# A change to a kernel

A Trainium2 kernel in raw Bass. Each change is traced through the code before it is run; then its result is given, and at the end why.

## The inputs

From the reference program:

~~~python
D_MODEL = 1024
BATCH = 1
SEQ = 128
DEPTH = 2
DEC_BATCH = 1
DEC_SEQ = 512
PAST_LEN = 256
GRID_W = 64
N_HEADS_A = 4
HEAD_DIM_A = 64
A_QK = N_HEADS_A * HEAD_DIM_A
A_V = N_HEADS_A * 2 * HEAD_DIM_A
D_INNER_B = D_MODEL // 2
HEAD_DIM_B = 64
N_HEADS_B = D_INNER_B // HEAD_DIM_B
N_GROUPS_B = 2
D_STATE = 128
D_CONV = 5
CONV_DIM_B = D_INNER_B + 2 * N_GROUPS_B * D_STATE
CHUNK = 128
W_IN0 = 4 * A_QK + A_V + D_INNER_B + CONV_DIM_B + 2 * N_HEADS_B
POOL_WINDOWS = (2, 4, 8, 16)
N_POOL_GROUPS = 4
POOL_GROUP_DIM = D_MODEL // N_POOL_GROUPS
D_FF = 4 * D_MODEL
N_MOD = 6
ROPE_BASE = 10000.0
LN_EPS = 1e-5
ALPHA = (2 * DEPTH) ** 0.25
BETA = (8 * DEPTH) ** -0.25
kernel_name = "diffattn_ssd_pool_prefix_dit_step"
~~~

The reference program's inputs, by name, type and shape:

~~~text
x_prompt: float32 [1, 128, 1024]
x_sample: float32 [1, 512, 1024]
cache_k_l0: float32 [1, 256, 2, 4, 64]
cache_v_l0: float32 [1, 256, 4, 128]
state_ssm_l0: float32 [1, 2, 8, 64, 128]
c: float32 [1, 1024]
c_ctx: float32 [1024]
w_mod_l0: float32 [1024, 6144]
b_mod_l0: float32 [6144]
w_in_l0: float32 [1024, 3088]
conv_w_l0: float32 [5, 1024]
conv_b_l0: float32 [1024]
a_log_l0: float32 [2, 8]
dt_bias_l0: float32 [2, 8]
d_skip_l0: float32 [8]
ssm_norm_w_l0: float32 [512]
lam_q1_l0: float32 [64]
lam_k1_l0: float32 [64]
lam_q2_l0: float32 [64]
lam_k2_l0: float32 [64]
subln_w_l0: float32 [128]
w_out_l0: float32 [1024, 1024]
ln1_g_l0: float32 [1024]
ln1_b_l0: float32 [1024]
w_up_l0: float32 [1024, 4096]
w_down_l0: float32 [4096, 1024]
ln2_g_l0: float32 [1024]
ln2_b_l0: float32 [1024]
w_mod_l1: float32 [1024, 6144]
b_mod_l1: float32 [6144]
w_in_l1: float32 [1024, 1024]
pool_w_l1: float32 [4, 256, 256]
pool_scale_l1: float32 [1024]
w_out_l1: float32 [1024, 1024]
ln1_g_l1: float32 [1024]
ln1_b_l1: float32 [1024]
w_up_l1: float32 [1024, 4096]
w_down_l1: float32 [4096, 1024]
ln2_g_l1: float32 [1024]
ln2_b_l1: float32 [1024]
~~~

## The kernel

This version passes the check below. Parts that the changes do not touch are left out, as marked.

~~~python
import math
from contextlib import ExitStack
import numpy as np
import concourse.bass as bass
from concourse import mybir
F32 = mybir.dt.float32
F32R = mybir.dt.float32r
ALU = mybir.AluOpType
ACT = mybir.ActivationFunctionType
AX = mybir.AxisListType
P = 128
D = 1024
KT = D // P
# ... lines 14 to 18 left out
BW = 256
BLK = KT * BW
# ... lines 21 to 42 left out
def shape_tables():
# ... lines 44 to 60 left out
    for g, w in enumerate(POOL_W):
        for pos, _, n in SEG:
            tt = np.arange(n)
            lo, hi = np.clip(tt - w // 2, 0, n), np.clip(tt + w - w // 2, 0, n)
            icnt[g, pos:pos + n] = np.float32(w) / (hi - lo).astype(np.float32)
    return (np.ascontiguousarray(head), np.ascontiguousarray(ssd),
            np.ascontiguousarray(rope.astype(np.float32)), icnt)
def weight_stream():
    s = []
    for q in range(4):
        s += [("mod", 0, q), ("mod", 0, 4 + q)]
        if q < 2:
            s += [("in", 0, C_XBC + BW * q)]
    s += [("in", 0, C_XBC + BW * j) for j in (2, 3)]
    s += [("in", 0, c) for c in (C_V, C_V + BW, 0, BW, 2 * BW)]
    mods = [(0, b) for b in list(range(8, 12)) + list(range(12, 20))]
    mods += [(1, b) for b in list(range(0, 8)) + list(range(12, 20))] + [(0, b) for b in range(20, 24)]
    for c, n in ((3 * BW, 2), (C_Z, 3), (C_Z + BW, 2)):
# ... lines 79 to 81 left out
    for layer in range(2):
        if layer == 1:
            s += [("mod", 1, 8), ("in", 1, 0), ("mod", 1, 9)] + [("in", 1, BW * j) for j in range(1, 4)] + [("pool", 1, 0)]
# ... lines 85 to 95 left out
def build(nc, A, O):
    S = weight_stream()
    NS = len(S)
# ... lines 99 to 109 left out
    w_k = [k for k in range(NS) if S[k][0] != "mod"]
    W_OUT = [w_ord[next(k for k in range(NS) if S[k][:2] == ("out", l))] for l in range(2)]
# ... lines 112 to 116 left out
    with ctx:
# ... lines 118 to 151 left out
        modrow = at("modrow", 203.6875, [P, 3, BW])
# ... lines 153 to 237 left out
        ps = ctx.enter_context(nc.psum_tensor("ps", [P, 8 * 512], F32))
        def bank(b, lo=0, hi=512):
            return ps[:, b * 512 + lo:b * 512 + hi]
# ... lines 241 to 244 left out
        mod_main, mod_row, mod_tr, mod_out = sem("mod_main"), sem("mod_row"), sem("mod_tr"), sem("mod_out")
# ... lines 246 to 287 left out
        acc_ok = sem("acc_ok")
# ... lines 289 to 297 left out
        u_mm, u_ev, pl_f, pl_hi, pl_lo, px_mm, px_f, px_hi, px_lo = (sem(n) for n in
            ("u_mm", "u_ev", "pl_f", "pl_hi", "pl_lo", "px_mm", "px_f", "px_hi", "px_lo"))
# ... lines 300 to 302 left out
        (x_prompt, x_sample, cache_k, cache_v, state_ssm, c_in, c_ctx) = (
            A[n] for n in ("x_prompt", "x_sample", "cache_k_l0", "cache_v_l0", "state_ssm_l0", "c", "c_ctx"))
        y_prompt, y_sample, new_k, new_v, new_ssm = O
        LAST = [(0, 0), (0, 1), (1, 0), (1, 1), (0, 2), (1, 2), (0, 3), (0, 4), (1, 3), (1, 4)]
        OUT_BANK = [4, 5, 6, 7, 3]
        TURN = (((0, 1), (2, 4), (0, 1), (5, 6), (7, 4)), ((0, 1), (2, 3), (0, 1), (4, 5), (6, 7)))
        TURN_AT = ((1, 2), (1, 2), (1, 2))
        LAST_BANK = [6, 4, 7, 5, 6, 7, 4, 5, 6, 7]
        LAST_FREE = [67, 69, 68, 70, 71, 73, 72, 74, 75, 76]
        FIRST = [(n, hf) for hf in range(2) for n in range(4)]
        def mlp_steps(eng):
            seq = [("up", 0), ("up", 1)]
            for c in range(NCHUNK - 1):
                seq += [("up", 2 * c + 2), ("up", 2 * c + 3), ("down", 2 * c), ("down", 2 * c + 1)]
            seq += [("down", 2 * NCHUNK - 2), ("down", 2 * NCHUNK - 1)]
            for kind, n in seq[2:PRE]:
                yield kind, n, None
            with eng.Fori(0, 2) as i:
                for kind, n in seq[PRE:PRE + BODY]:
                    yield kind, n, i
            for kind, n in seq[PRE + 2 * BODY:-2]:
                yield kind, n, None
        SITES = 32
        M_TAIL = 8 + SITES
# ... lines 327 to 333 stand in the diff
                return ATT_SLOT[k]
            if k in OUT_SLOT:
                return OUT_SLOT[k]
            return k % RING0 if k < FIRST_K else k % 2
        def raw_block(k):
            if k >= FIRST_K and raw_slot(k) == 2:
                return raw_pool[:] if k in OUT_SLOT else raw_att[:]
            if k in ATT_SLOT and raw_slot(k) > 2:
                return raw_split[raw_slot(k) - 3][:]
            if k in OUT_SLOT and raw_slot(k) > 2:
                return raw_gate[raw_slot(k) - 3][:]
            return raw[:, raw_slot(k), :] if raw_slot(k) < 2 else raw_more[:, raw_slot(k) - 2, :]
        def raw_before(k):
            same = [j for j in range(k) if raw_slot(j) == raw_slot(k)]
            return same[-1] if same else -1
        def raw_ready(eng, k, i=None):
            v_ = 16 * sum(raw_slot(j) == raw_slot(k) for j in range(k + 1))
            eng.wait_ge(raw_ld[raw_slot(k)], v_ if i is None else i * 64 + v_)
        def lin(v_, per, i):
            return v_ if i is None else i * per + v_
        K_UP = [next(k for k in range(NS) if S[k][:2] == ("up", l)) for l in range(2)]
        def read_by_pe(w):
            kind, layer, i = S[w_k[w]]
            if kind == "in":
# ... lines 358 to 360 left out
            if kind == "out":
                return out_mm, OUTS * layer + (5, 10, 10 + LAST.index((0, 4)) + 1, 20)[w - W_OUT[layer]], 0
# ... lines 363 to 366 left out
            if i >= 14:
                return dn_mm, DOWNS * layer + 70 + LAST.index((i - 14, 4)) + 1, 0
            return dn_mm, DOWNS * layer + 5 * i + 5, 20
        PRE, BODY = 10, 8
        NPROD, NCOMB = 7, 7
        SU, NS_UP, CONV_UP = 4, 12, 8
        OUTS, UPS, DOWNS = 4 * NT, CONV_UP + NS_UP * NPROD, 16 * NT
        PAR = [w % 2 for w in W_UP]
        PIECES = ((0,), (1, 2), (3,), (4,), (5,), (6,))
        def strassen(w):
            kind, _, n = S[w_k[w]]
            return kind == "up" and n >= SU
        def ring(w):
            kind, layer, _ = S[w_k[w]]
# ... lines 381 to 383 left out
            if w in W_OUT:
# ... lines 385 to 389 left out
        for w in range(nw):
            FREE.append([])
            for g, its in enumerate(ring(w)):
                need = {}
                for pos in its:
# ... lines 395 to 397 left out
                    if strassen(pw):
                        _, layer, n = S[w_k[pw]]
# ... lines 400 to 410 left out
        def at_ring(buf, its, cols=None):
            lo = its[0] % 4 * 512
            return buf[:, its[0] // 4, lo:lo + 512 * len(its)]
        def piece(w, g):
            k = w_k[w]
            r = raw_block(k)
            if not strassen(w):
                n = BLK // len(ring(w))
                return r[:, g * n:(g + 1) * n]
            r = r.rearrange("p (k n) -> p k n", n=BW)
            if g in (1, 4):
                return sb[:, 0:2, :] if g == 1 else sb[:, 2, :]
            return (r[:, 0:4, 0:P], None, r[:, 0:4, P:BW], r[:, 4:8, 0:P], None, r[:, 4:8, P:BW])[g]
        def ring_piece(buf, w, g):
            ap = at_ring(buf, ring(w)[g])
            if strassen(w) and g != 4:
                return ap.rearrange("p (k n) -> p k n", n=512 if g == 1 else P)
            return ap
        def sums_of(layer, u):
            return 4 * (NS_UP * layer + u - SU)
        SKIP = 17
        M_MIX = 8
        GATE_SUM, GATE_TURN = (9, 14, 16, 18), (10, 15, 17, 19)
        AFTER_SUM, AFTER_TURN = M_MIX + 10 + 12, M_MIX + 10 + 14
        ROWS_OF_GATE = (M_MIX + 4, M_TAIL, M_TAIL + 4, M_TAIL + 8)
        ROWS_OF_VECS = M_TAIL - 4
        def rows_stored(eng, m):
            for n in range(3):
# ... lines 439 to 446 stand in the diff
            if j % 3 == 2:
                return A["gate_parts"][GATES.index((layer, j)), :, :, cols]
            return A["vec_parts"][VECS.index((layer, j // 3 * 3)), :, j % 3, :, cols]
        block = ctx.enter_context(nc.Block())
        @block.sync
        def _(sp):
            def load(k, i=None):
                if k == THIRD_K:
                    sp.wait_ge(ib_mm, 8 * NT)
                if k == POOL_K + 1:
# ... lines 457 to 463 stand in the diff
                    sp.wait_ge(mod_main, m_ord[j] + 1)
                elif j >= 0:
                    sp.wait_ge(lo_done, lin(OPS[w_ord[j] + 1], PER, i))
                kind, layer, n = S[k]
                if kind == "up":
                    c0 = n * BW if i is None else bass.ds(i * (4 * BW) + n * BW, BW)
                    src = A[f"w_up_l{layer}"][:, slice(c0, c0 + BW) if i is None else c0]
                elif kind == "down":
                    r0 = (n // 2) * CHUNK
                    rows = slice(r0, r0 + CHUNK) if i is None else bass.ds(i * (2 * CHUNK) + r0, CHUNK)
                    src = A[f"w_down_l{layer}"][rows, (n % 2) * 512:(n % 2) * 512 + 512]
                elif kind == "out":
                    src = A[f"w_out_l{layer}"][(n % 2) * 512:(n % 2) * 512 + 512, (n // 2) * 512:(n // 2) * 512 + 512]
                elif kind == "pool":
                    src = A["pool_w_l1"].rearrange("g k n -> (g k) n")
                elif kind == "mod":
                    src = A[f"w_mod_l{layer}"][:, n * BW:(n + 1) * BW]
                else:
                    src = A[f"w_{kind}_l{layer}"][:, n:n + BW]
                src = src.rearrange("(k p) n -> p k n", p=P)
                sp.dma_start(raw_block(k).rearrange("p (k n) -> p k n", n=src.shape[2]), src) \
                    .then_inc(raw_ld[raw_slot(k)], 16)
            sp.dma_start(head[:], A["t_head"]).then_inc(ld_head, 16)
            sp.dma_start(vec_rows[0:8, 0, :], A["c"].rearrange("a (k p) -> (a k) p", p=P)).then_inc(ld_vec, 16)
# ... lines 488 to 514 left out
        def _(pool):
# ... lines 516 to 529 left out
            pool.wait_ge(mod_main, M_MIX)
# ... lines 531 to 643 left out
            pool.wait_ge(mod_main, M_TAIL + 2)
# ... lines 645 to 660 left out
        def _(pe):
# ... lines 662 to 670 left out
            def half_still(out, w_of, a_of, hf, nk):
                for k in range(nk):
                    for still, part in ((0, 0), (0, 1), (1, 0)):
                        mm = pe.matmul(out, w_of(still, k), a_of(part, k, hf),
                                       start=(k == 0 and part == 0 and still == 0),
                                       stop=(k == nk - 1 and still == 1))
                return mm
            def tokens_still(out, a_of, w_of, nk, first=True, last=True):
                for k in range(nk):
                    for still, part in ((0, 0), (0, 1), (1, 0)):
                        mm = pe.matmul(out, a_of(still, k), w_of(part, k),
                                       start=(first and k == 0 and part == 0 and still == 0),
                                       stop=(last and k == nk - 1 and still == 1))
                return mm
            def w_cols(w, row, lo, n):
                return lambda part, k: WP[part][:, w % 2, k * row + lo:k * row + lo + n]
            def h_cols(buf, k0=0):
                return lambda part, k, hf: buf[part][:, k0 + k, hf * HALF:(hf + 1) * HALF]
            def h_tile(buf, t, k0=0):
                return lambda part, k: buf[part][:, k0 + k, t * P:(t + 1) * P]
            def mod_product(m):
                raw_ready(pe, mod_k[m])
                if m < M_MIX:
                    lo = 6 * 512
# ... lines 695 to 701 stand in the diff
                    if m == AFTER_TURN:
                        pe.wait_ge(gate_cp, 1)
                for k in range(KT):
                    g = k % 4
                    mm = pe.matmul(ps[32 * g:32 * g + 32, lo:lo + BW], cpad[:, k, :],
                                   raw_block(mod_k[m])[:, k * BW:(k + 1) * BW], start=(k < 4), stop=(k >= 4))
                mm.then_inc(mod_main, 1)
            def mod_turn(m):
                pe.wait_ge(mod_row, m + 1)
                if m >= 1:
                    pe.wait_ge(mod_out, m)
                for n in range(2):
                    mm = pe.transpose(bank(7, n * P, (n + 1) * P), modrow[:, m % 3, n * P:(n + 1) * P], ident)
                mm.then_inc(mod_tr, 1)
            def gate_sum(n, slot, b, lo):
                pe.wait_ge(gate_rows_ld, 16 * (n + 1))
                pe.matmul(bank(b, lo, lo + 16), sum_rows[slot][0:64], sum16[0:64], start=True, stop=True).then_inc(mod_tr, 1)
            def gate_turn(n, b, lo):
                pe.wait_ge(mod_out, M_MIX + n + 1)
                pe.transpose(ps[0:16, b * 512 + lo:b * 512 + lo + P], gateT[:], ident).then_inc(mod_tr, 1)
            pe.wait_ge(ld_head, 16)
            pe.wait_ge(ld_vec, 16 * 7)
            pe.transpose(bank(6, 0, 72), vec_rows[0:72, 0, :], ident[0:72, 0:72])
            pe.transpose(bank(6, 128, 224), vec_rows[0:96, 2, :], ident[0:96, 0:96]).then_inc(vec_tr, 1)
# ... lines 726 to 736 left out
            def conv_in(f, ks):
# ... lines 738 to 740 left out
                return weights_still((bank(b, 0, HALF), bank(b + 1, 0, HALF)), w_cols(f // 2, BW, (f % 2) * P, P),
                                     h_cols(HP), KT, ks)
            mod_product(0)
            mod_product(1)
            mod_turn(0)
            mod_turn(1)
            mod_product(2)
            mod_product(3)
# ... lines 749 to 752 left out
            mod_product(4)
            conv_in(0, (2, 3))
            mod_product(5)
# ... lines 756 to 758 left out
            mod_product(6)
            conv_in(2, (0, 1, 2, 3))
            mod_product(7)
# ... lines 762 to 771 left out
            pe.wait_ge(mod_row, M_MIX)
            pe.wait_ge(mod_out, M_MIX)
# ... lines 774 to 786 left out
            def project_in(g):
# ... lines 788 to 796 left out
                tokens_still(bank(4 + g % 2, 0, BW), h_tile(HP, t), w_cols(4 + ib, BW, 0, BW), KT).then_inc(ib_mm, 1)
# ... lines 798 to 816 left out
            def chunk_sums():
                pe.wait_ge(dt_ok, 1)
                pe.wait_ge(mask_ok, 1)
                pe.wait_ge(mod_out, M_MIX)
# ... lines 821 to 836 left out
            todo = [M_MIX]
            def site_product():
                if todo[0] < M_MIX + SITES:
                    mod_product(todo[0])
# ... lines 841 to 1025 left out
                    if a < NA + 2:
                        turn_y(2 * (a - NA) + 1)
            def turn(i, t):
                pe.wait_ge(ln_n, NT * i + t + 1)
                if t in (2, 4):
                    pe.wait_ge(ln_ma, NT * i + t // 2)
                if t == 1 and i != 1:
                    pe.wait_ge(gate_cp, i + 2)
                if t == 0 and i == 2:
                    pe.wait_ge(gate_cp, 3)
                if t == 3 and i == 1:
                    pe.wait_ge(mod_row, M_TAIL + 2)
                for f in range(KT):
                    mm = pe.transpose(bank(TURN[i % 2][t][f // 4], (f % 4) * P, (f % 4 + 1) * P), x[:, t, f * P:(f + 1) * P],
                                      ident)
                mm.then_inc(ln_tr, 1)
            def project_out(layer):
                half = (4, 0) if layer == 0 else (0, 4)
                if layer == 0:
                    turn_o(0)
                    turn_o(1)
                if layer == 0:
                    pe.wait_ge(mod_row, M_TAIL)
                    pe.wait_ge(gate_cp, 1)
                for j in range(2):
# ... lines 1051 to 1058 stand in the diff
                                pe.wait_ge(pt_ev, NA)
                                pe.wait_ge(my_lo, 5)
                                pe.wait_ge(o_ev, NT)
                        if layer == 0 and j == 1:
                            pe.wait_ge(mix_lo, t + 1)
                        if layer == 1 and (j, t) == (0, 2):
                            pe.wait_ge(mod_row, 48)
                        tokens_still(bank(OUT_BANK[t]), h_tile(HP, t, half[j]), w_cols(w, 512, 0, 512), 4, j == 0, j == 1) \
                            .then_inc(out_mm, 1)
# ... lines 1068 to 1073 stand in the diff
                if layer == 0:
                    pe.wait_ge(vec_rows_ld, 16 * 3)
                    for n in range(3):
                        pe.matmul(bank(2, 32 * n, 32 * n + 32), sum_rows[n][:], sum32, start=True, stop=True) \
                            .then_inc(mod_tr, 1)
                gate_sum(2 * layer + 1, (3, 1)[layer], 2, 96)
                for n, (j, t) in enumerate(LAST):
                    if n == 2:
                        gate_turn(2 * layer + 1, 2, 128)
                    w = W_OUT[layer] + 2 + j
                    if t == 0:
                        pe.wait_ge(lo_done, OPS[w + 1])
                    if j == 0:
                        pe.wait_ge(out_ev, 2 * NT * layer + t + 1)
                    tokens_still(bank(OUT_BANK[t]), h_tile(HP, t, half[j]), w_cols(w, 512, 0, 512), 4, j == 0, j == 1) \
                        .then_inc(out_mm, 1)
                    last_turns(2 * layer, n)
            def last_turns(i, n):
                if n == LAST.index((1, 2)):
                    turn(i, 0)
                if n == LAST.index((0, 3)):
                    turn(i, 1)
                if n == LAST.index((0, 4)):
                    turn(i, 2)
            def last_down(layer):
                for n, (j, t) in enumerate(LAST):
                    d = 14 + j
                    w = w_ord[S.index(("down", layer, d))]
                    if t == 0:
                        pe.wait_ge(lo_done, OPS[w + 1])
                    if n == 0:
                        pe.wait_ge(sq_lo, 4 * NCHUNK * layer + 4 * NCHUNK)
                    pe.wait_ge(acc_ok, DOWNS * layer + LAST_FREE[n])
                    tokens_still(bank(LAST_BANK[n]), h_tile(UP_, t, 4), w_cols(w, 512, 0, 512), 4).then_inc(dn_mm, 1)
# ... lines 1108 to 1115 stand in the diff
                    if f % 2 == 0:
                        pe.wait_ge(lo_done, OPS[w + f // 2 + 1])
                    if n == 0:
                        pe.wait_ge(ln_lo, NT * i + 3)
                    if n == 4:
                        pe.wait_ge(ln_lo, NT * i + 5)
                    half_still(bank(4 * hf + f, 0, HALF), w_cols(w + f // 2, BW, (f % 2) * P, P), h_cols(HP), hf, KT) \
                        .then_inc(half1 if hf else half0, 1)
                    if n == TURN_AT[i][0]:
                        turn(i, 3)
                    if n == TURN_AT[i][1]:
                        turn(i, 4)
            def product(b, w, item, moving):
                pos = (item + 4 * (S[w_k[w]][1] and PAR[1] or PAR[0])) % 8
                for k in range(4):
                    for still, part in ((0, 0), (0, 1), (1, 0)):
                        lo = pos % 4 * 512 + k * P
                        mm = pe.matmul(bank(b, 0, HALF), WP[still][:, pos // 4, lo:lo + P], moving(part, k),
                                       start=(k == 0 and still == 0 and part == 0), stop=(k == 3 and still == 1))
                return mm
            def h_part(k0, hf):
                return lambda part, k: HP[part][:, k0 + k, hf * HALF:(hf + 1) * HALF]
            def t_part(k0, hf, low):
                return lambda part, k: low[:, k, :] if part else thi[:, k0 + k, hf * HALF:(hf + 1) * HALF]
# ... lines 1140 to 1142 left out
            def up(layer, u, i=None):
                w = w_ord[S.index(("up", layer, u))]
                if u < SU:
                    pe.wait_ge(lo_done, OPS[w + 1])
                    for m in range(2):
# ... lines 1148 to 1150 left out
                        weights_still((bank(b, 0, HALF), bank(b + 1, 0, HALF)), w_cols(w, BW, m * P, P),
# ... lines 1152 to 1168 left out
            def down(layer, d, i=None):
# ... lines 1170 to 1173 left out
                for t in range(NT):
                    g = 5 * d + t
                    if g >= 4:
                        pe.wait_ge(acc_ok, DOWNS * layer + lin(g - 3, 20, i))
                    tokens_still(bank(4 + g % 4), h_tile(UP_, t, 4 * (c % 2)), w_cols(w, 512, 0, 512), 4) \
                        .then_inc(dn_mm, 1)
            def mlp(layer):
                first_units(2 * layer, W_UP[layer], half_mm, up_mm)
                for kind, n, i in mlp_steps(pe):
                    (up if kind == "up" else down)(layer, n, i)
                last_down(layer)
            project_out(0)
            mlp(0)
            first_units(1, W_IN1, half_mm, u_mm)
            for jb in range(2, 4):
                w = W_IN1 + jb
                pe.wait_ge(lo_done, OPS[w + 1])
                for m in range(2):
                    f = 2 * jb + m
                    pe.wait_ge(u_ev, 1 if f == 4 else f - 1)
                    b = 2 * (f % 2)
                    weights_still((bank(b, 0, HALF), bank(b + 1, 0, HALF)), w_cols(w, BW, m * P, P), h_cols(HP), KT) \
                        .then_inc(u_mm, 1)
            w = W_IN1 + 4
            pe.wait_ge(lo_done, OPS[w + 1])
            for f in range(KT):
# ... lines 1200 to 1215 stand in the diff
        def _(act):
            def split_hi(w, i=None, ops=None):
                _, layer, u = S[w_k[w]]
                raw_ready(act, w_k[w], i)
                for g in ops or range(len(ring(w))):
                    for s_, val, per in FREE[w][g]:
                        act.wait_ge(s_, lin(val, per, i))
                    if strassen(w) and g in (1, 2, 4):
# ... lines 1224 to 1230 stand in the diff
                elif m >= 3:
                    act.wait_ge(mod_tr, m - 2)
                act.activation(modrow[:, m % 3, :], ps[:, lo:lo + BW], ACT.Copy).then_inc(mod_row, 1)
            def store_rows(m):
                act.wait_ge(mod_row, m + 1)
                for c in range(2):
                    act.dma_start(stored_at(m)[:, c], modrow[c:128:32, m % 3, :]).then_inc(row_st[m % 3], 16)
            def copy_gate(n, b, lo):
                act.wait_ge(mod_tr, GATE_TURN[n])
                if n >= 1:
                    act.wait_ge(gate_out, 16 * n)
                act.activation(gate_row[0:16], ps[0:16, b * 512 + lo:b * 512 + lo + P], ACT.Copy).then_inc(gate_cp, 1)
            def store_gate(n):
                act.wait_ge(gate_cp, n + 1)
                act.dma_start(A["gate_sums"][n], gate_row[0:16]).then_inc(gate_out, 16)
            def six(b, cols):
                return ps[:, b * 512:b * 512 + cols]
            for t in range(NT):
                src = x_sample[0, t * P:(t + 1) * P, :] if t < LAT else x_prompt[0]
                act.dma_start(x[:, t, :], src).then_inc(x_ld[t], 16)
            for n, name in enumerate(("ln1_g_l0", "ln1_b_l0", "ln2_g_l0", "ln2_b_l0", "ln1_g_l1", "ln1_b_l1")):
                act.dma_start(vec_rows[8 * n:8 * n + 8, 1, :], A[name].rearrange("(k p) -> k p", p=P)).then_inc(ld_ln, 16)
            act.wait_ge(vec_cp, 1)
            act.activation(thc[:, 0, :], vecT[:, 0:16], ACT.Tanh, scale=0.5).then_inc(small_act, 1)
            act.wait_ge(lam_s, 2)
            act.activation(lexp, lsum, ACT.Exp).then_inc(small_act, 1)
# ... lines 1257 to 1260 left out
            for q in range(4):
                mod_rows(2 * q)
                mod_rows(2 * q + 1)
# ... lines 1264 to 1266 left out
                if q < 2:
                    split_hi(q)
# ... lines 1269 to 1278 left out
            for jb in range(4):
                for m in range(2):
# ... lines 1281 to 1290 left out
                    if m == 1 and jb < 3:
                        split_hi(jb + 2)
                    if f >= 1:
                        conv_tanh(f - 1)
            def evac_v(g):
                ib, t = g // NT, g % NT
                act.wait_ge(ib_mm, g + 1)
                act.activation(v[:, 2 + t, ib * BW:(ib + 1) * BW], bank(4 + g % 2, 0, BW), ACT.Copy).then_inc(v_ev, 1)
# ... lines 1299 to 1319 left out
            todo = [M_MIX, M_MIX]
            def site_rows():
                if todo[0] < M_MIX + SITES:
                    mod_rows(todo[0])
                    todo[0] += 1
            def site_store():
                if todo[1] < todo[0]:
                    store_rows(todo[1])
                    todo[1] += 1
            def tanh_z(g):
# ... lines 1330 to 1332 left out
                act.activation(zth[:, g % 2, :], bank(4 + g % 2, 0, BW), ACT.Tanh, scale=0.5).then_inc(ib_z, 1)
# ... lines 1334 to 1336 left out
            for g in range(2 * NT):
                if g % NT == 0:
                    split_hi(5 + g // NT)
# ... lines 1340 to 1355 left out
            for g in range(2 * NT, 4 * NT):
                if g % NT == 0:
                    split_hi(5 + g // NT)
# ... lines 1359 to 1367 left out
            for j in range(2 * NT):
# ... lines 1369 to 1374 left out
                if j in (2, 8):
                    split_hi(9 + j // 8)
# ... lines 1377 to 1381 left out
            for j in range(2 * NT + 1, 4 * NT):
# ... lines 1383 to 1388 left out
                if j == 13:
                    split_hi(11)
# ... lines 1391 to 1433 left out
            for a in range(NA + 5):
# ... lines 1435 to 1449 left out
                if SKIP - 4 <= a < SKIP:
                    split_hi(W_OUT[0], None, (a - SKIP + 4,))
# ... lines 1452 to 1470 left out
            def affine(i, t):
                if i == 2 and t == 0:
                    act.wait_ge(lo_done, OPS[W_OUT[1] + 4])
# ... lines 1474 to 1483 left out
            def last_norms(i, w):
# ... lines 1485 to 1489 left out
                split_hi(w)
                affine(i, 2)
                split_hi(w + 1)
                if i == 1:
                    mod_rows(M_TAIL)
                    mod_rows(M_TAIL + 1)
# ... lines 1496 to 1526 left out
            def high_u(layer, u, m, i=None):
                n, c = 2 * u + m, u // 2
                act.wait_ge(sq_f[layer], lin(32 * layer + n + 1, 8, i))
                if c >= 2:
                    act.wait_ge(dn_mm, DOWNS * layer + lin(10 * (c - 1), 20, i))
                act.activation(uhi[:, 4 * (c % 2) + n % 4, :], quad[u % 2][m], ACT.Copy).then_inc(sq_hi, 1)
            def mlp(layer):
                for n, (f, hf) in enumerate(FIRST):
                    first_relu(layer, f, hf)
                    if n == 5:
                        split_hi(W_UP[layer] + 2)
                late = False
                for kind, n, i in mlp_steps(act):
                    w = w_ord[S.index((kind, layer, n))]
                    if kind == "down":
                        split_hi(w + 1, i, (0, 1, 2) if strassen(w + 1) else None)
                        late = True
                        continue
                    if n < SU:
                        split_hi(w + 1)
# ... lines 1547 to 1552 left out
                    if late:
                        split_hi(w, i, (3, 4, 5))
                        late = False
                    first_quad(layer, n, i)
                    if strassen(w + 1):
                        split_hi(w + 1, i, (0, 1, 2, 3, 4))
                        high_u(layer, n, 0, i)
                        split_hi(w + 1, i, (5,))
                    else:
                        split_hi(w + 1, i)
                        high_u(layer, n, 0, i)
                    high_u(layer, n, 1, i)
                split_hi(w_ord[S.index(("down", layer, 15))])
            def pool_high(f):
                act.wait_ge(pl_f, f + 1)
                w2 = POOL_W[f // 2] // 2
                pos, t0, cnt = SEG[0]
                act.activation(uhi[:, f, t0:t0 + cnt], pb[:, f % 3, pos - w2:pos - w2 + cnt], ACT.Copy)
                pos, t0, cnt = SEG[1]
                act.activation(uhi[:, f, t0:t0 + cnt], pb[:, f % 3, pos - w2:pos - w2 + cnt], ACT.Copy).then_inc(pl_hi, 1)
            act.wait_ge(mod_main, M_TAIL)
            for j in range(1, 4):
                split_hi(W_OUT[0] + j)
# ... lines 1576 to 1580 left out
            store_rows(M_TAIL)
            store_rows(M_TAIL + 1)
            def evac_u(f, hf):
                if hf == 0:
                    if f < 4:
                        act.wait_ge(half_mm, 4 + f + 1)
                    else:
                        act.wait_ge(u_mm, f + 1)
                    if f == 0:
                        act.wait_ge(zeros, 4)
                    if f >= 2:
                        act.wait_ge(pl_f, f - 1)
                    act.activation(ub[:, f % 2, 8:8 + HALF], bank(f if f < 4 else 2 * (f % 2), 0, HALF), ACT.Copy)
                    return
                b = 4 + f if f < 4 else 2 * (f % 2) + 1
                act.wait_ge(u_mm, f + 1)
                act.activation(ub[:, f % 2, 8 + HALF:520], bank(b, 0, 512 - HALF), ACT.Copy)
                act.activation(ub[:, f % 2, 536:664], bank(b, 512 - HALF, HALF), ACT.Copy).then_inc(u_ev, 1)
            for f, hf in ((0, 0), (1, 0), (0, 1), (1, 1)):
                evac_u(f, hf)
            split_hi(W_IN1 + 2)
            pool_high(0)
            for f in range(2, KT):
                evac_u(f, 0)
                evac_u(f, 1)
# ... lines 1606 to 1612 stand in the diff
                    act.wait_ge(px_lo, f - 1)
                r = tmp[:, f % 2, 0:TOK]
                act.activation(r.rearrange("p (b n) -> p b n", b=2), two(2 * (f % 2)), ACT.Copy,
# ... lines 1616 to 1631 stand in the diff
            split_hi(W_OUT[1] + 2)
            split_hi(W_OUT[1] + 3)
            copy_gate(3, 2, 128)
            store_gate(3)
            last_norms(2, W_UP[1])
            mlp(1)
            def moments(t):
                act.wait_ge(x_sum, t + 1)
                act.activation(tmp[:, 0, :], x[:, t, :], ACT.Copy, accum_out=lnmv[:, t, 0:1]).then_inc(x_mean, 1)
                act.wait_ge(x_mean, 3 * t + 1)
                act.activation(lnve[:, t, 0:1], lnmv[:, t, 0:1], ACT.Copy, scale=-1.0 / D).then_inc(x_mean, 1)
                act.wait_ge(x_mean, 3 * t + 2)
                act.activation(tmp[:, 1, :], x[:, t, :], ACT.Square, bias=lnve[:, t, 0:1],
                               accum_out=lnve[:, t, 1:2]).then_inc(x_mean, 1)
            for t in range(LAT):
                moments(t)
        @block.vector
        def _(dve):
            vn = [0]
            def mark(ins):
                ins.then_inc(vs, 1)
                vn[0] += 1
            def settle():
                dve.wait_ge(vs, vn[0])
            def split_lo(w, i=None, ops=None):
                for g in ops or range(len(ring(w))):
                    dve.wait_ge(hi_done, lin(OPS[w] + g + 1, PER, i))
                    dve.tensor_tensor(ring_piece(wlo, w, g), piece(w, g), ring_piece(whi, w, g).bitcast(F32),
                                      ALU.subtract).then_inc(lo_done, 1)
# ... lines 1661 to 1679 left out
            def gate_bias(n, b, lo):
                layer, j = GATES[n]
                dve.wait_ge(mod_tr, GATE_SUM[n])
                dve.tensor_tensor(gateT[:].rearrange("p (c f) -> p c f", c=2),
                                  bank(b, lo, lo + 16).rearrange("p (c f) -> p c f", c=2),
# ... lines 1685 to 1716 left out
            for q in range(4):
# ... lines 1718 to 1720 left out
                for f in (2 * q, 2 * q + 1):
                    for c, (lo, hi) in enumerate(((0, 512), (512, TOK))):
                        ins = dve.tensor_scalar(xT[:, f, lo:hi], xT[:, f, lo:hi], modT[:, 0, 1, f, c:c + 1],
# ... lines 1724 to 1727 left out
                if q < 2:
                    split_lo(q)
# ... lines 1730 to 1751 left out
            for jb in range(4):
                for m in range(2):
                    f = 2 * jb + m
                    if m == 1 and jb < 3:
                        split_lo(jb + 2)
# ... lines 1757 to 1759 left out
            split_lo(5)
# ... lines 1761 to 1777 left out
            split_lo(6)
# ... lines 1779 to 1813 left out
            def evac_in(g):
                n, blk, t = g - 2 * NT, g // NT - 2, g % NT
                src = bank(4 + g % 2, 0, BW)
# ... lines 1817 to 1852 left out
            def evac_z(g):
                t, half = g % NT, g // NT - 6
                dve.wait_ge(ib_z, g - 6 * NT + 1)
                dve.scalar_tensor_tensor(zs[:, t, half * BW:(half + 1) * BW], zth[:, g % 2, :], 1.0,
                                         bank(4 + g % 2, 0, BW), ALU.add, ALU.mult).then_inc(ib_ev, 1)
# ... lines 1858 to 1898 left out
            for g in range(2 * NT, 4 * NT):
                evac_in(g)
                if g in (2 * NT + 2, 3 * NT + 2):
                    split_lo(5 + g // NT)
# ... lines 1903 to 1914 left out
            for j in range(2 * NT):
# ... lines 1916 to 1918 left out
                if j in (3, 9):
                    split_lo(9 + j // 8)
# ... lines 1921 to 1931 left out
            for s in range(8):
# ... lines 1933 to 1935 left out
                if j == 14:
                    split_lo(11)
# ... lines 1938 to 1991 left out
            for a in range(NA + 7):
# ... lines 1993 to 2013 left out
                if SKIP - 4 <= a < SKIP:
                    split_lo(W_OUT[0], None, (a - SKIP + 4,))
# ... lines 2016 to 2036 left out
            def down_group(layer, d, t, i=None):
                g = 5 * d + t
                dst = acc[:, t, (d % 2) * 512:(d % 2) * 512 + 512]
                dve.wait_ge(dn_mm, DOWNS * layer + lin(g + 1, 20, i))
                if g < 10:
                    dve.tensor_copy(dst, bank(4 + g % 4)).then_inc(acc_ok, 1)
                    return
                dve.wait_ge(acc_ok, DOWNS * layer + lin(g - 9, 20, i))
                dve.tensor_tensor(dst, dst, bank(4 + g % 4), ALU.add).then_inc(acc_ok, 1)
            def gated_sum(layer, t):
# ... lines 2047 to 2049 left out
                dve.wait_ge(acc_ok, DOWNS * layer + 65 + t + 1)
# ... lines 2051 to 2054 left out
            def last_group(layer, n):
                j, t = LAST[n]
                cols = slice(j * 512, (j + 1) * 512)
                dve.wait_ge(dn_mm, DOWNS * layer + 70 + n + 1)
                dve.wait_ge(acc_pre[layer], NT * layer + t + 1)
                dve.tensor_tensor(pg[:, n % 2, :], bank(LAST_BANK[n]), gate[:, 0, int(t == LAT), cols],
                                  ALU.mult).then_inc(acc_ok, 1)
                dve.wait_ge(acc_ok, DOWNS * layer + 70 + n + 1)
# ... lines 2063 to 2116 left out
            def weight_sums(w, i=None):
                _, layer, u = S[w_k[w]]
                c = sums_of(layer, u)
                r = raw_block(w_k[w]).rearrange("p (k n) -> p k n", n=BW)
                a11, a12, a21, a22 = r[:, 0:4, 0:P], r[:, 4:8, 0:P], r[:, 0:4, P:BW], r[:, 4:8, P:BW]
                s2, s1, s4 = (sb[:, n, :].rearrange("p (k n) -> p k n", n=P) for n in range(3))
                raw_ready(dve, w_k[w], i)
# ... lines 2124 to 2168 left out
            def up_step(layer, u, i, late):
# ... lines 2170 to 2175 left out
                if late:
                    split_lo(w, i, (3, 4, 5))
                if two_ups:
                    weight_sums(w + 1, i)
                    split_lo(w + 1, i, (0,))
# ... lines 2181 to 2184 left out
                split_lo(w + 1, i, (1,) if two_ups else (0,))
                combine(q22, q12, 3, layer, pr + 4, c + 2, i)
                combine(q21, q21, 3, layer, pr + 4, c + 2, i)
                split_lo(w + 1, i, (2,) if two_ups else (1,))
                combine(q11, q11, 0, layer, pr + 5, c + 1, i)
                if two_ups:
                    split_lo(w + 1, i, (3,))
# ... lines 2192 to 2194 left out
                if two_ups:
                    split_lo(w + 1, i, (4,))
# ... lines 2197 to 2200 left out
                if two_ups:
                    split_lo(w + 1, i, (5,))
# ... lines 2203 to 2224 left out
            def mlp(layer):
                for n, (f, hf) in enumerate(FIRST):
                    first_low(layer, f, hf)
                    if n == 5:
                        split_lo(W_UP[layer] + 2)
# ... lines 2230 to 2232 left out
                for kind, n, i in mlp_steps(dve):
# ... lines 2234 to 2238 left out
                    if kind == "up":
                        split_lo(w + 1)
# ... lines 2241 to 2257 left out
                    split_lo(w + 1, i, (0, 1, 2) if strassen(w + 1) else None)
                    for t in range(NT):
                        down_group(layer, n, t, i)
                        if n == 13:
                            if t == LAT:
                                split_lo(w_ord[S.index(("down", layer, 15))])
# ... lines 2264 to 2276 left out
                for n in range(8):
# ... lines 2278 to 2282 left out
                    if n == 6:
                        split_lo(W_IN1)
# ... lines 2285 to 2288 left out
                split_lo(W_IN1 + 1)
# ... lines 2290 to 2293 left out
            def project_out(layer):
                split_lo(W_OUT[layer] + 1)
# ... lines 2296 to 2300 left out
                split_lo(W_OUT[layer] + 2)
# ... lines 2302 to 2309 left out
                split_lo(W_OUT[layer] + 3)
# ... lines 2311 to 2316 left out
                split_lo(W_UP[layer])
# ... lines 2318 to 2321 left out
                split_lo(W_UP[layer] + 1)
# ... lines 2323 to 2328 left out
            def pooled(f):
                g = f // 2
                dve.wait_ge(u_ev, f + 1)
# ... lines 2332 to 2348 left out
                                           ic[:, g % 2, pos:pos + cnt], ALU.mult))
                settle()
                pos, cnt = SEG[0][0], SEG[1][0] + P - SEG[0][0]
                dve.scalar_tensor_tensor(res[:, pos - w2:pos - w2 + cnt], res[:, pos - w2:pos - w2 + cnt],
                                         1.0 / POOL_W[g], ub[:, f % 2, pos:pos + cnt], ALU.mult, ALU.subtract) \
                    .then_inc(pl_f, 1)
            def pooled_low(f):
                dve.wait_ge(pl_hi, f + 1)
                w2 = POOL_W[f // 2] // 2
                for n, (pos, t0, cnt) in enumerate(SEG):
                    ins = dve.tensor_tensor(ulo[:, f, t0:t0 + cnt], pb[:, f % 3, pos - w2:pos - w2 + cnt],
                                            uhi[:, f, t0:t0 + cnt].bitcast(F32), ALU.subtract)
                    if n == 0:
                        mark(ins)
                ins.then_inc(pl_lo, 1)
            split_lo(W_IN1 + 2)
            for f in range(KT):
                pooled(f)
                if f in (3, 5):
                    split_lo(W_IN1 + (f + 3) // 2)
                if f >= 1:
                    pooled_low(f - 1)
            pooled_low(KT - 1)
            for f in range(KT):
# ... lines 2373 to 2380 stand in the diff
          "w_mod_l0", "b_mod_l0", "w_in_l0", "conv_w_l0", "conv_b_l0", "a_log_l0", "dt_bias_l0", "d_skip_l0",
          "ssm_norm_w_l0", "lam_q1_l0", "lam_k1_l0", "lam_q2_l0", "lam_k2_l0", "subln_w_l0", "w_out_l0",
          "ln1_g_l0", "ln1_b_l0", "w_up_l0", "w_down_l0", "ln2_g_l0", "ln2_b_l0",
          "w_mod_l1", "b_mod_l1", "w_in_l1", "pool_w_l1", "pool_scale_l1", "w_out_l1",
          "ln1_g_l1", "ln1_b_l1", "w_up_l1", "w_down_l1", "ln2_g_l1", "ln2_b_l1"]
OUTPUTS = [(1, P, D), (1, LAT * P, D), (1, P, 2, NH_A, DH), (1, P, NH_A, 2 * DH), (1, 2, NH_B, 64, P)]
def kernel(**inputs):
    import concourse.bacc as bacc
    from concourse.bass_utils import run_bass_kernel_spmd
    nc = bacc.Bacc("TRN2", target_bir_lowering=False, num_devices=1)
    arrays, aps = {}, {}
    tables = dict(zip(("t_head", "t_ssd", "t_rope", "t_icnt"), shape_tables()))
    for name in INPUTS + list(tables):
        a = np.ascontiguousarray(tables[name] if name in tables else inputs[name])
        arrays[f"in_{name}"] = a
        aps[name] = nc.dram_tensor(f"in_{name}", a.shape, mybir.dt.from_np(a.dtype), kind="ExternalInput").ap()
    outs = [nc.dram_tensor(f"out_{i}", s, F32, kind="ExternalOutput").ap() for i, s in enumerate(OUTPUTS)]
    for name, shape in (("x_spill", (NT * P, D)), ("gate_parts", (4, 4, 2, D)), ("vec_parts", (3, 4, 2, 2, D)),
                        ("gate_sums", (4, 16, P))):
        aps[name] = nc.dram_tensor(name, shape, F32, kind="Internal").ap()
    build(nc, aps, outs)
    r = run_bass_kernel_spmd(nc, [arrays], core_ids=[0])
    return tuple(r.results[0][f"out_{i}"] for i in range(len(OUTPUTS)))
~~~

## The check

Each version is built for the chip and then run in the instruction-level simulator with its race detector on. The run must end, and the outputs must be finite and agree with the reference within bounds. A version can fail by a data race, a semaphore race, a deadlock, NaN or inf, wrong values, a read of memory that it has not written, or a refusal by the build. The simulator fills memory that was never written with NaN and refuses most reads of bytes that still belong to an earlier tile. The race detector takes semaphore waits and drains, with what follows from them, as order. Queue order serves between TensorE's matmuls and transposes, except in the row-tile case below; on another engine it does not order a compute instruction's write after an earlier compute instruction's read, whatever the distance. It also counts as data races, when nothing orders them, two engines on one PSUM bank and 32-partition quadrant, reads included; two matmuls from different row tiles of one tiling mode into one bank and quadrant; and two Pool instructions in which different Q7 cores both read or both write the same 16 partitions, the cores being counted from each operand's start partition. A wait on an engine's compute instruction covers its earlier compute instructions. Most reads of SBUF or PSUM bytes last written under another tensor's name are refused, padding included.

## Change 1, to the kernel above

~~~diff
--- before.py
+++ after.py
@@ -327,7 +327,7 @@
         THIRD_K = mod_k[22]
         POOL_K = w_k[W_IN1 + 4]
         MIX_K = mod_k[M_TAIL]
-        OUT_SLOT = dict(zip(range(MIX_K, MIX_K + 17), (4, 0, 2, 1, 0, 1, 0, 3, 4, 1, 2, 0, 3, 4, 1, 0, 2)))
+        OUT_SLOT = dict(zip(range(MIX_K, MIX_K + 17), (4, 0, 2, 1, 0, 1, 0, 3, 4, 1, 0, 3, 4, 1, 2, 0, 3)))
         ATT_SLOT = dict(zip(range(THIRD_K, THIRD_K + 22), (2, 0, 1, 3, 4, 2, 0, 1, 3, 4, 2, 0, 1, 3, 4, 2, 0, 3, 4, 1, 0, 1)))
         def raw_slot(k):
             if k in ATT_SLOT:
@@ -439,8 +439,10 @@
                 eng.wait_ge(row_st[n], 32 * sum(j % 3 == n for j in range(M_MIX, m)))
         def tail_bank(m):
             if m in (M_TAIL, M_TAIL + 1):
-                return 4 + m - M_TAIL
+                return 4
             return 6 if m > M_TAIL and m % 2 else 7
+        def tail_lo(m):
+            return tail_bank(m) * 512 + BW * (m == M_TAIL + 1)
         def stored_at(m):
             _, layer, b = S[mod_k[m]]
             j, cols = b // 4, slice(b % 4 * BW, (b % 4 + 1) * BW)
@@ -457,7 +459,7 @@
                     sp.wait_ge(acc_ok, DOWNS)
                 if k == MIX_K + 2:
                     sp.wait_ge(acc_pre[0], 2)
-                if k == w_k[W_OUT[1]]:
+                if k == w_k[W_OUT[1] + 1]:
                     sp.wait_ge(pl_lo, KT)
                 j = raw_before(k)
                 if j >= 0 and S[j][0] == "mod":
@@ -695,7 +697,7 @@
                     if m >= 1:
                         pe.wait_ge(mod_row, m)
                 else:
-                    lo = tail_bank(m) * 512
+                    lo = tail_lo(m)
                     pe.wait_ge(mod_row, m if m <= M_TAIL else m - 1)
                     if m == AFTER_SUM:
                         pe.wait_ge(mod_out, M_MIX + 1)
@@ -1051,8 +1053,10 @@
                     w = W_OUT[layer] + j
                     pe.wait_ge(lo_done, OPS[w + 1])
                     for t in range(NT):
-                        if layer == 1 and j == 0:
-                            pe.wait_ge(px_lo, KT)
+                        if layer == 1 and t == 0:
+                            pe.wait_ge(px_lo, 4 if j == 0 else KT)
+                        if layer == 1 and (j, t) == (0, 4):
+                            pe.wait_ge(px_f, KT)
                         if layer == 0 and j == 0:
                             pe.wait_ge(my_lo, 4 if t == LAT else t + 1)
                             if t == 0:
@@ -1068,6 +1072,7 @@
                         if layer == 0 and j == 0 and t < 3:
                             turn_o(2 + t)
                         if layer == 1 and (j, t) == (0, 3):
+                            pe.wait_ge(px_f, KT)
                             gate_sum(2, 0, 1, 0)
                         if layer == 1 and (j, t) == (1, 0):
                             gate_turn(2, 1, 128)
@@ -1108,8 +1113,8 @@
                     if layer == 0:
                         last_turns(1, n)
                 if layer == 0:
+                    pe.wait_ge(acc_ok, DOWNS * layer + 77)
                     for n in range(2):
-                        pe.wait_ge(acc_ok, DOWNS * layer + 77 + n)
                         mod_product(M_TAIL + n)
             def first_units(i, w, half0, half1):
                 for n, (f, hf) in enumerate(FIRST):
@@ -1200,16 +1205,14 @@
                 g, m = f // 2, f % 2
                 pe.wait_ge(pl_lo, 2 * g + 2)
                 if f < 2:
-                    pe.wait_ge(u_ev, KT)
+                    pe.wait_ge(u_ev, KT - 1 + f)
                 else:
                     pe.wait_ge(px_f, f - 1)
                 b = 2 * (f % 2)
                 weights_still((bank(b, 0, HALF), bank(b + 1, 0, HALF)), w_cols(w, BW, 2 * g * BW + m * P, P),
                               h_cols(UP_, 2 * g), 2).then_inc(px_mm, 1)
-                if f < 4:
+                if f < 6:
                     mod_product(M_TAIL + 2 + f)
-            mod_product(46)
-            mod_product(47)
             project_out(1)
             mlp(1)
         @block.scalar
@@ -1224,7 +1227,7 @@
                         act.wait_ge(sums, lin(sums_of(layer, u) + {1: 2, 2: 3, 4: 4}[g], 16, i))
                     act.activation(ring_piece(whi, w, g), piece(w, g), ACT.Copy).then_inc(hi_done, 1)
             def mod_rows(m):
-                lo = (6 if m < M_MIX else tail_bank(m)) * 512
+                lo = 6 * 512 if m < M_MIX else tail_lo(m)
                 act.wait_ge(mod_main, m + 1)
                 if m >= M_MIX + 3:
                     act.wait_ge(row_st[m % 3], 32 * ((m - M_MIX) // 3))
@@ -1606,7 +1609,6 @@
                 pool_high(f - 1)
                 if f in (3, 5):
                     split_hi(W_IN1 + (f + 3) // 2)
-            pool_high(KT - 1)
             for f in range(KT):
                 act.wait_ge(px_mm, f + 1)
                 if f >= 2:
@@ -1616,16 +1618,14 @@
                                scale=vecT[:, 64 + f:65 + f]).then_inc(px_f, 1)
                 act.wait_ge(px_f, f + 1)
                 act.activation(hhi[:, f, :], r, ACT.Copy).then_inc(px_hi, 1)
-                if 1 <= f < 5:
+                if f == 0:
+                    pool_high(KT - 1)
+                if 1 <= f < 7:
                     store_rows(M_TAIL + 1 + f)
-                if 3 <= f < 7:
-                    split_hi(W_OUT[1], None, (f - 3,))
                 if f < 4:
+                    split_hi(W_OUT[1], None, (f,))
+                if f < 6:
                     mod_rows(M_TAIL + 2 + f)
-            mod_rows(46)
-            mod_rows(47)
-            store_rows(46)
-            store_rows(47)
             split_hi(W_OUT[1] + 1)
             copy_gate(2, 1, 128)
             store_gate(2)
@@ -2373,8 +2373,8 @@
                 dve.wait_ge(px_hi, f + 1)
                 dve.tensor_tensor(hlo[:, f, :], tmp[:, f % 2, 0:TOK], hhi[:, f, :].bitcast(F32), ALU.subtract) \
                     .then_inc(px_lo, 1)
-                if 3 <= f < 7:
-                    split_lo(W_OUT[1], None, (f - 3,))
+                if f < 4:
+                    split_lo(W_OUT[1], None, (f,))
             project_out(1)
             mlp(1)
 INPUTS = ["x_prompt", "x_sample", "cache_k_l0", "cache_v_l0", "state_ssm_l0", "c", "c_ctx",
~~~

### Trace

1. The diff, in order.
- OUT_SLOT: raw slots of the last seven loads from MIX_K change (index 10: 2→0, 11: 0→3, 12: 3→4, 13: 4→1, 14: 1→2, 16: 2→3).
- `tail_bank` is 4 for both M_TAIL and M_TAIL+1; new `tail_lo` puts the second 256 columns up.
- SP: the `pl_lo` wait moves from load W_OUT[1] to load W_OUT[1]+1.
- `mod_product` and `mod_rows` take `tail_lo`.
- project_out(1): `px_lo` wait becomes 4 for j=0 and KT for j=1; `px_f` waits before bank 1 and bank 3.
- last_down(0): one `acc_ok` wait of 77 replaces 77 and 78.
- PE pool product: `u_ev` KT-1+f for f<2; mod products 42 to 47 move into the loop.
- ACT: pool_high(7), row stores, W_OUT[1] splits and rows 42 to 47 are rescheduled.
- DVE: the W_OUT[1] low splits move to f=0..3.

2. Constants: M_MIX=8, SITES=32, so M_TAIL=40. Mods 40 and 41 are the two issued after last_down(0); 42 to 47 follow in the pool loop. `tail_lo(40)` = 4*512 = 2048; `tail_lo(41)` = 2048+256 = 2304. Each writes 256 fp32 columns, so both lie in bank 4, columns 0..255 and 256..511. The column tiles `ps[32 * g:32 * g + 32, ...]` cover all four quadrants each time.

3. Is bank 4 free of the down products at `acc_ok` 77? LAST_BANK = [6,4,7,5,6,7,4,5,6,7] has bank 4 at n=1 and n=6. last_group(6) increments to 70+6+1 = 77. Bank 5 (n=7, 78) is no longer used by these products, so dropping 78 loses nothing there.

4. Does product 41 clear product 40's accumulate bits harmfully? `start=(k < 4)` clears bits, not data, over the bank and written quadrant. Group 40 has finished its matmuls by then in TensorE order, so its sums stay. Numerically the sharing is sound.

5. What orders the reader of product 40 against the writer of product 41? PE runs `for n in range(2): mod_product(M_TAIL + n)`. Inside, `pe.wait_ge(mod_row, m if m <= M_TAIL else m - 1)`: m=40 waits for mod_row 40, and m=41 waits for mod_row 41-1 = 40 too. mod_row 40 means rows 0..39 are copied. Row 40 is the increment to 41, so product 41 does not wait for the copy of product 40. In the old code that was right, since the two stood in banks 4 and 5.

6. The reader: ACT's `mod_rows(M_TAIL)` waits `mod_main` 41, then activates from `ps[:, 2048:2304]`, all 128 partitions of bank 4. mod_main 41 is product 40's increment; product 41's is 42. So ACT may read bank 4 while PE writes columns 256..511 of the same bank and quadrants. The Trainium skill's PSUM page says that a TensorE write and a ScalarE read of one bank and quadrant collide even at disjoint columns, with an error raised and wrong data for the reader.

7. Might another wait close it? On PE's side product 41 has `raw_ready(pe, mod_k[41])`. With 40=(1,8) and 41=(1,9), the printed start of layer 1's stream is mod 40, in 0, mod 41, so mod 41 is index 2, slot 2. Its load waits `acc_pre[0]` 2 and the previous holder of slot 2; neither is row 40. The `AFTER_SUM` and `AFTER_TURN` waits match m = 30 and 32 only.

8. On ACT's side, could mod_rows(40) be held until product 41 has ended? The printed lines before it in last_norms are `split_hi(w)`, `affine(i, 2)`, `split_hi(w + 1)`; W_IN1 and W_IN1+1 are loads at indices 1 and 3, both before anything that needs mod 41's product. turn(1,2) is issued in last_turns, ahead of the mod products. The PE line that waits `mod_row` M_TAIL+2 is in turn(1,3), after both products. Lines 1474 to 1489 are left out, but the mod_main wait itself names only 41. Nothing printed orders the two accesses either way.

9. The second reader, mod_rows(41), waits mod_main 42, after both products. No conflict from that side.

10. The pool-loop products: 42 in bank 7, 43 in bank 6, 44 in 7. Product 44 waits mod_row 43, which is the copy of row 42, so the m-1 wait suits alternating banks. Row stores: mod_rows(45) needs row 42 stored (f=1, used at f=3), 46 needs 43, 47 needs 44. These close.

11. Does moving pool_high(7) after f=0 make a cycle? ACT f=0 needs px_mm 1, which needs pl_lo 2 and u_ev 7. pool_high(7) then needs pl_f 8, from DVE's pooled(7), which waits only on u_ev 8 among printed lines. DVE's pooled_low(7) follows. PE needs pl_lo 8 only at f=6. No cycle shows. u_ev 7 frees banks 0 and 1 (f=6), u_ev 8 frees banks 2 and 3.

12. project_out(1): j=0 reads HP blocks 0..3, covered by px_lo 4; bank 3 at (0,4) and bank 1 for gate_sum follow px_f 8; bank 6 at (0,2) follows mod_row 48. These are ordered.

13. Slots: the last out block now stays in raw_gate[0], whose overlay partner and later writer are in left-out lines; nothing is concluded. The order of loads from index 7 on is also left out. The new slot 2 at index 14 fits the moved `pl_lo` wait if W_OUT[1]+1 stands there.

14. Weighing: steps 5 to 8 give an unordered TensorE write and ScalarE read in bank 4, all quadrants, near the end of layer 0's MLP, before any of the pool-loop changes run. No semaphore cycle appears and values would be right if timing were kind, so the forecast is a data race in PSUM, between product 41 and the copy of row 40.

Verdict before the run: it fails with a data race (chance of passing: 6 in 100).

### Result

The version failed with a data race.

~~~text
PsumBankConflict: PSUM bank conflict (core 0): Activation READ(ps) and the earlier PE WRITE(ps) both use PSUM bank 4, partitions 0-31, and nothing orders them: the earlier instruction is PE instruction #4978 and engine Activation is only synchronized with PE instructions through #4973.
Prior Instruction I-6023 :  PE Matmult out=[dt.float32@ps_set+2304:[[4096, 32], [1, 256]]] in=[dt.float32@raw_pool_54_set+1024:[[2048, 128], [1, 256]], dt.float32@cpad_69_set+128:[[256, 128], [1, 32]]] start_tensor_calc=False stop_tensor_calc=True tile_size=(128, 32) tile_position=(0, 0) 
Current Instruction I-10486 : ACT Activation wait:S[row_store1]>=320 out=[dt.float32@modrow_73_set+256:[[768, 128], [1, 256]]] in=[dt.float32@ps_set+2048:[[4096, 128], [1, 256]], 0, 1, 0] func=ActivationFunctionType.Copy  update:S[mod_row]++1
~~~

## Trying a fix

Steps 5 and 6 found this fault. `ps_set+2304` is `tail_lo(41)`, the write by product 41 (#4978, k=4); `ps_set+2048` is the copy of row 40, which waits only for #4973, product 40's last matmul. Product 41 must wait for `mod_row` 41.

~~~diff
--- before.py
+++ after.py
@@ -699,5 +699,5 @@
                 else:
                     lo = tail_lo(m)
-                    pe.wait_ge(mod_row, m if m <= M_TAIL else m - 1)
+                    pe.wait_ge(mod_row, m if m <= M_TAIL + 1 else m - 1)
                     if m == AFTER_SUM:
                         pe.wait_ge(mod_out, M_MIX + 1)
~~~

Product 41 now follows the copy of row 40, while products 42 to 47 keep their waits in alternating banks. A deadlock is unlikely: `mod_rows(M_TAIL)` follows splits and `affine(1, 2)`, whose printed PE inputs precede product 41. The remaining risk is a hidden fault in the later pool loop or slots: the overlay of `raw_gate[0]`, or `tmp` written before `pooled(7)` is awaited, both resting on left-out lines. Chance of passing: 73 in 100.

The patched version passed the check.

The run confirms that the added wait cures the race; no hidden fault showed in the simulator, and it was not run on a chip. "Product 41 must wait" is too strong: a wait of `mod_rows(M_TAIL)` for `mod_main` 42 would order the two accesses as well. The patch keeps the shared bank and gives up the overlap of product 41, and of the PE work queued behind it, with row 40's copy. The risks that the forecast laid to left-out lines were guesses, and none showed.

## Why change 1 failed

The deciding rule is in the Trainium skill's PSUM page and the check's rules: two engines may not use one bank and quadrant together, even at disjoint columns. Before the change the two products had banks 4 and 5, so the same waits were enough. By that page a chip would be harmed too if the accesses overlap; this kernel was not run on one.

The trace in hindsight. The forecast was right, and for the cause the message names. Steps 5 and 6 decided it. Step 1 is false at "mod products 42 to 47 move into the loop": 42 to 45 stood there already under `if f < 4`, and only 46 and 47 move in. Its ACT entry has the same slip for "rows 42 to 47": rows 42 to 45 are copied in the same iterations as before. Step 1 also says that the slots of the last seven loads change, but its own list has six: index 15 keeps slot 0. None of these errors touches the verdict.

Step 8 rested partly on left-out lines before and inside last_norms; the message settles its doubt, since nothing orders the two accesses. The slot and out-block doubts of step 13 were left to unprinted lines; the patched version, which changes only the wait, passed with those slots in the simulator.

To carry over. When two matmul results that had separate PSUM banks are packed into one bank and share a quadrant, check that the copy of the first waits for the second product's completion, or that the second product waits for that copy; disjoint columns do not separate them.
